# Final mixture-of-experts combine for the sample rows, spread over 128 partitions as two half-width column blocks, with its loads, overflow gather, weights and stores

A Trainium2 kernel in raw Bass, reviewed for correctness before it was run.

## The reference

~~~python
import math, functools
import jax, jax.numpy as jnp
from jax import lax
import numpy as np
D_MODEL = 1024
BATCH = 1
SEQ = 256
DEPTH = 1
DEC_BATCH = 8
DEC_SEQ = 8
PAST_LEN = 256
PAGE_SIZE = 128
MLSTM_HEADS = 4
MLSTM_HEAD_DIM = D_MODEL // MLSTM_HEADS
MLSTM_WIDTH = MLSTM_HEADS * MLSTM_HEAD_DIM
MLSTM_CHUNK = 128
FOX_HEADS = 8
FOX_HEAD_DIM = D_MODEL // FOX_HEADS
FOX_WIDTH = FOX_HEADS * FOX_HEAD_DIM
Q_BLOCK = 128
N_GROUPS = 4
EXPERTS_PER_GROUP = 8
N_EXPERTS = N_GROUPS * EXPERTS_PER_GROUP
TOP_K_IN_GROUP = 2
D_EXPERT = D_MODEL // 4
RMS_EPS = 1e-6
SPLIT_SIZES = (MLSTM_WIDTH, MLSTM_WIDTH, MLSTM_WIDTH, MLSTM_WIDTH, MLSTM_HEADS, MLSTM_HEADS,
               FOX_WIDTH, FOX_WIDTH, FOX_WIDTH, FOX_HEADS, D_MODEL, D_MODEL)
N_IN = sum(SPLIT_SIZES)
kernel_name = "hybrid_mlstm_fox_hmoe_step"
def rmsnorm(x, g):
    xf = x.astype(jnp.float32)
    y = xf * lax.rsqrt(jnp.mean(xf * xf, axis=-1, keepdims=True) + RMS_EPS)
    return (y * g.astype(jnp.float32)).astype(x.dtype)
def mlstm_chunk(carry, xs):
    C, n, m = carry
    q, k, v, ig, lf = xs
    L = q.shape[2]
    b = jnp.cumsum(lf, axis=-1)
    causal = jnp.tril(jnp.ones((L, L), dtype=bool))
    log_w = jnp.where(causal, b[..., :, None] - b[..., None, :] + ig[..., None, :], -jnp.inf)
    log_inter = b + m[..., None]
    m_t = jnp.maximum(log_inter, jnp.max(log_w, axis=-1))
    w_intra = jnp.exp(log_w - m_t[..., None])
    w_inter = jnp.exp(log_inter - m_t)
    s = jnp.einsum('bhtd,bhsd->bhts', q, k) * w_intra
    num = w_inter[..., None] * jnp.einsum('bhtd,bhde->bhte', q, C) + jnp.einsum('bhts,bhse->bhte', s, v)
    den = w_inter * jnp.einsum('bhtd,bhd->bht', q, n) + jnp.sum(s, axis=-1)
    h = num / jnp.maximum(jnp.abs(den), jnp.exp(-m_t))[..., None]
    m_new = m_t[..., -1]
    decay_state = jnp.exp(b[..., -1] + m - m_new)
    w_rows = jnp.exp(b[..., -1:] - b + ig - m_new[..., None])
    C_new = decay_state[..., None, None] * C + jnp.einsum('bhs,bhsd,bhse->bhde', w_rows, k, v)
    n_new = decay_state[..., None] * n + jnp.einsum('bhs,bhsd->bhd', w_rows, k)
    return (C_new, n_new, m_new), h
def mlstm_sequence(q, k, v, ig, lf, C0, n0, m0):
    B, H, T, Dh = q.shape
    L = MLSTM_CHUNK if T % MLSTM_CHUNK == 0 else T
    n_chunks = T // L
    def chunkify(a):
        return jnp.moveaxis(a.reshape(a.shape[:2] + (n_chunks, L) + a.shape[3:]), 2, 0)
    carry0 = (C0.astype(jnp.float32), n0.astype(jnp.float32), m0.astype(jnp.float32))
    (C, n, m), h = lax.scan(mlstm_chunk, carry0,
                            (chunkify(q), chunkify(k), chunkify(v), chunkify(ig), chunkify(lf)))
    h = jnp.moveaxis(h, 0, 2).reshape(B, H, T, Dh)
    return h, C, n, m
def fox_attention(q, k, v, F_q, F_k, q_start):
    B, T, H, Dh = q.shape
    S = k.shape[1]
    k_pos = jnp.arange(S)
    q_pos = q_start + jnp.arange(T)
    Fk_t = jnp.transpose(F_k, (0, 2, 1))
    scale = Dh ** -0.5
    def attend(blk):
        qb, Fqb, pb = blk
        s = jnp.einsum('bqhd,bkhd->bhqk', qb, k).astype(jnp.float32) * scale
        s = s + jnp.transpose(Fqb, (0, 2, 1))[..., None] - Fk_t[:, :, None, :]
        s = jnp.where(k_pos[None, :] <= pb[:, None], s, -jnp.inf)
        p = jax.nn.softmax(s, axis=-1)
        return jnp.einsum('bhqk,bkhd->bqhd', p.astype(v.dtype), v)
    if T > Q_BLOCK and T % Q_BLOCK == 0:
        nb = T // Q_BLOCK
        blocks = (jnp.moveaxis(q.reshape(B, nb, Q_BLOCK, H, Dh), 1, 0),
                  jnp.moveaxis(F_q.reshape(B, nb, Q_BLOCK, H), 1, 0),
                  q_pos.reshape(nb, Q_BLOCK))
        out = lax.map(attend, blocks)
        return jnp.moveaxis(out, 0, 1).reshape(B, T, H, Dh)
    return attend((q, F_q, q_pos))
def hierarchical_moe(h, w_router_group, b_router_group, w_router_expert, b_router_expert, w_gate, w_up, w_down):
    B, T, D = h.shape
    t = h.reshape(B * T, D)
    g_prob = jax.nn.softmax((t @ w_router_group).astype(jnp.float32) + b_router_group.astype(jnp.float32), axis=-1)
    g_p, g_idx = lax.top_k(g_prob, 1)
    g_onehot = jax.nn.one_hot(g_idx[:, 0], N_GROUPS, dtype=jnp.float32)
    e_logits = ((t @ w_router_expert).astype(jnp.float32) + b_router_expert.astype(jnp.float32)
                ).reshape(B * T, N_GROUPS, EXPERTS_PER_GROUP)
    e_in = jnp.einsum('ng,nge->ne', g_onehot, e_logits)
    e_prob = jax.nn.softmax(e_in, axis=-1)
    e_p, e_idx = lax.top_k(e_prob, TOP_K_IN_GROUP)
    e_p = e_p / jnp.sum(e_p, axis=-1, keepdims=True)
    w_group = jnp.sum(jax.nn.one_hot(e_idx, EXPERTS_PER_GROUP, dtype=jnp.float32) * e_p[..., None], axis=1) * g_p
    combine = (g_onehot[:, :, None] * w_group[:, None, :]).astype(h.dtype)
    out = jnp.zeros_like(t)
    for g in range(N_GROUPS):
        sl = slice(g * EXPERTS_PER_GROUP, (g + 1) * EXPERTS_PER_GROUP)
        hg = jax.nn.silu(jnp.einsum('nd,edf->nef', t, w_gate[sl])) * jnp.einsum('nd,edf->nef', t, w_up[sl])
        out = out + jnp.einsum('nef,efd->nd', hg * combine[:, g, :, None], w_down[sl])
    return out.reshape(B, T, D)
def hybrid_layer(x, k_past, v_past, lf_past, C0, n0, m0,
                 norm1_g, w_in, b_igate, b_fgate_mlstm, b_fgate_fox, mlstm_norm_g, q_norm_g, k_norm_g,
                 w_branch_mlstm, w_branch_fox, w_out, norm2_g, w_router_group, b_router_group,
                 w_router_expert, b_router_expert, w_gate, w_up, w_down):
    f32 = jnp.float32
    B, T, _ = x.shape
    h = rmsnorm(x, norm1_g)
    proj = h @ w_in
    bounds = np.cumsum(SPLIT_SIZES)[:-1].tolist()
    mq, mk, mv, mo, mi, mf, fq, fk, fv, ff, ga, gb = jnp.split(proj, bounds, axis=-1)
    def heads_first(a):
        return a.reshape(B, T, MLSTM_HEADS, MLSTM_HEAD_DIM).transpose(0, 2, 1, 3).astype(f32)
    q_a = heads_first(mq)
    k_a = heads_first(mk) * (MLSTM_HEAD_DIM ** -0.5)
    v_a = heads_first(mv)
    ig = (mi.astype(f32) + b_igate.astype(f32)).transpose(0, 2, 1)
    lf_a = jax.nn.log_sigmoid(mf.astype(f32) + b_fgate_mlstm.astype(f32)).transpose(0, 2, 1)
    h_a, C, n, m = mlstm_sequence(q_a, k_a, v_a, ig, lf_a, C0, n0, m0)
    h_a = rmsnorm(h_a.transpose(0, 2, 1, 3), mlstm_norm_g).reshape(B, T, MLSTM_WIDTH)
    h_a = (jax.nn.sigmoid(mo.astype(f32)) * h_a).astype(x.dtype)
    branch_a = h_a @ w_branch_mlstm
    q_b = rmsnorm(fq.reshape(B, T, FOX_HEADS, FOX_HEAD_DIM), q_norm_g)
    k_b = rmsnorm(fk.reshape(B, T, FOX_HEADS, FOX_HEAD_DIM), k_norm_g)
    v_b = fv.reshape(B, T, FOX_HEADS, FOX_HEAD_DIM)
    lf_b = jax.nn.log_sigmoid(ff.astype(f32) + b_fgate_fox.astype(f32))
    past_len = k_past.shape[1]
    k_all = jnp.concatenate([k_past.astype(k_b.dtype), k_b], axis=1)
    v_all = jnp.concatenate([v_past.astype(v_b.dtype), v_b], axis=1)
    F_all = jnp.cumsum(jnp.concatenate([lf_past.astype(f32), lf_b], axis=1), axis=1)
    o_b = fox_attention(q_b, k_all, v_all, F_all[:, past_len:], F_all, past_len)
    branch_b = o_b.reshape(B, T, FOX_WIDTH).astype(x.dtype) @ w_branch_fox
    merged = jax.nn.sigmoid(ga) * branch_a + jax.nn.sigmoid(gb) * branch_b
    x = x + merged @ w_out
    x = x + hierarchical_moe(rmsnorm(x, norm2_g), w_router_group, b_router_group,
                             w_router_expert, b_router_expert, w_gate, w_up, w_down)
    return x, k_b, v_b, lf_b, C, n, m
def setup_inputs(seed: int = 0) -> dict:
    key = jax.random.key(seed)
    ks = jax.random.split(key, 32)
    n_pages = PAST_LEN // PAGE_SIZE
    n_phys = (DEC_BATCH * n_pages * 5) // 4
    def normal(k, shape, scale=1.0, shift=0.0):
        return shift + scale * jax.random.normal(k, shape, jnp.float32)
    page_table = jax.random.permutation(ks[9], n_phys)[:DEC_BATCH * n_pages].reshape(DEC_BATCH, n_pages).astype(jnp.int32)
    return {
        "x_prompt": normal(ks[0], (BATCH, SEQ, D_MODEL)),
        "x_sample": normal(ks[1], (DEC_BATCH, DEC_SEQ, D_MODEL)),
        "cache_k": normal(ks[2], (DEPTH, n_phys, PAGE_SIZE, FOX_HEADS, FOX_HEAD_DIM)),
        "cache_v": normal(ks[3], (DEPTH, n_phys, PAGE_SIZE, FOX_HEADS, FOX_HEAD_DIM)),
        "cache_lf": jax.nn.log_sigmoid(normal(ks[4], (DEPTH, n_phys, PAGE_SIZE, FOX_HEADS), 0.5, 3.0)),
        "state_C": normal(ks[5], (DEPTH, DEC_BATCH, MLSTM_HEADS, MLSTM_HEAD_DIM, MLSTM_HEAD_DIM), 0.1),
        "state_n": normal(ks[6], (DEPTH, DEC_BATCH, MLSTM_HEADS, MLSTM_HEAD_DIM), 0.1),
        "state_m": normal(ks[7], (DEPTH, DEC_BATCH, MLSTM_HEADS), 0.5, 1.0),
        "page_table": page_table,
        "norm1_g": normal(ks[10], (DEPTH, D_MODEL), 0.05, 1.0),
        "w_in": normal(ks[11], (DEPTH, D_MODEL, N_IN), D_MODEL ** -0.5),
        "b_igate": normal(ks[12], (DEPTH, MLSTM_HEADS), 0.1),
        "b_fgate_mlstm": normal(ks[13], (DEPTH, MLSTM_HEADS), 0.5, 3.0),
        "b_fgate_fox": normal(ks[14], (DEPTH, FOX_HEADS), 0.5, 3.0),
        "mlstm_norm_g": normal(ks[15], (DEPTH, MLSTM_HEADS, MLSTM_HEAD_DIM), 0.05, 1.0),
        "q_norm_g": normal(ks[16], (DEPTH, FOX_HEAD_DIM), 0.05, 1.0),
        "k_norm_g": normal(ks[17], (DEPTH, FOX_HEAD_DIM), 0.05, 1.0),
        "w_branch_mlstm": normal(ks[18], (DEPTH, MLSTM_WIDTH, D_MODEL), MLSTM_WIDTH ** -0.5),
        "w_branch_fox": normal(ks[19], (DEPTH, FOX_WIDTH, D_MODEL), FOX_WIDTH ** -0.5),
        "w_out": normal(ks[20], (DEPTH, D_MODEL, D_MODEL), D_MODEL ** -0.5),
        "norm2_g": normal(ks[21], (DEPTH, D_MODEL), 0.05, 1.0),
        "w_router_group": normal(ks[22], (DEPTH, D_MODEL, N_GROUPS), D_MODEL ** -0.5),
        "b_router_group": normal(ks[23], (DEPTH, N_GROUPS), 0.01),
        "w_router_expert": normal(ks[24], (DEPTH, D_MODEL, N_EXPERTS), D_MODEL ** -0.5),
        "b_router_expert": normal(ks[25], (DEPTH, N_EXPERTS), 0.01),
        "w_gate": normal(ks[26], (DEPTH, N_EXPERTS, D_MODEL, D_EXPERT), D_MODEL ** -0.5),
        "w_up": normal(ks[27], (DEPTH, N_EXPERTS, D_MODEL, D_EXPERT), D_MODEL ** -0.5),
        "w_down": normal(ks[28], (DEPTH, N_EXPERTS, D_EXPERT, D_MODEL), D_EXPERT ** -0.5),
    }
def reference(x_prompt, x_sample, cache_k, cache_v, cache_lf, state_C, state_n, state_m, page_table,
              norm1_g, w_in, b_igate, b_fgate_mlstm, b_fgate_fox, mlstm_norm_g, q_norm_g, k_norm_g,
              w_branch_mlstm, w_branch_fox, w_out, norm2_g, w_router_group, b_router_group,
              w_router_expert, b_router_expert, w_gate, w_up, w_down):
    f32 = jnp.float32
    bp = x_prompt.shape[0]
    bs = x_sample.shape[0]
    n_pages = page_table.shape[1]
    past = n_pages * PAGE_SIZE
    xp, xs = x_prompt, x_sample
    kp_l, vp_l, lfp_l, Cp_l, np_l, mp_l = [], [], [], [], [], []
    ks_l, vs_l, lfs_l, Cs_l, ns_l, ms_l = [], [], [], [], [], []
    for l in range(DEPTH):
        layer_params = (norm1_g[l], w_in[l], b_igate[l], b_fgate_mlstm[l], b_fgate_fox[l], mlstm_norm_g[l],
                        q_norm_g[l], k_norm_g[l], w_branch_mlstm[l], w_branch_fox[l], w_out[l], norm2_g[l],
                        w_router_group[l], b_router_group[l], w_router_expert[l], b_router_expert[l],
                        w_gate[l], w_up[l], w_down[l])
        empty_kv = jnp.zeros((bp, 0, FOX_HEADS, FOX_HEAD_DIM), xp.dtype)
        empty_lf = jnp.zeros((bp, 0, FOX_HEADS), f32)
        C0 = jnp.zeros((bp, MLSTM_HEADS, MLSTM_HEAD_DIM, MLSTM_HEAD_DIM), f32)
        n0 = jnp.zeros((bp, MLSTM_HEADS, MLSTM_HEAD_DIM), f32)
        m0 = jnp.zeros((bp, MLSTM_HEADS), f32)
        xp, kp, vp, lfp, Cp, nstp, mp = hybrid_layer(xp, empty_kv, empty_kv, empty_lf, C0, n0, m0, *layer_params)
        k_past = cache_k[l][page_table].reshape(bs, past, FOX_HEADS, FOX_HEAD_DIM)
        v_past = cache_v[l][page_table].reshape(bs, past, FOX_HEADS, FOX_HEAD_DIM)
        lf_past = cache_lf[l][page_table].reshape(bs, past, FOX_HEADS)
        xs, kss, vss, lfss, Cs, nsts, ms = hybrid_layer(xs, k_past, v_past, lf_past,
                                                         state_C[l], state_n[l], state_m[l], *layer_params)
        kp_l.append(kp); vp_l.append(vp); lfp_l.append(lfp); Cp_l.append(Cp); np_l.append(nstp); mp_l.append(mp)
        ks_l.append(kss); vs_l.append(vss); lfs_l.append(lfss); Cs_l.append(Cs); ns_l.append(nsts); ms_l.append(ms)
    return (xp, xs,
            jnp.stack(kp_l), jnp.stack(vp_l), jnp.stack(lfp_l),
            jnp.stack(ks_l), jnp.stack(vs_l), jnp.stack(lfs_l),
            jnp.stack(Cp_l), jnp.stack(np_l), jnp.stack(mp_l),
            jnp.stack(Cs_l), jnp.stack(ns_l), jnp.stack(ms_l))
_drawn_inputs = setup_inputs
def setup_inputs(seed=0):
    import zlib
    import numpy as np
    out = dict(_drawn_inputs(seed))
    spreads = {}
    factors = {'cache_lf': 2.984,
     'q_norm_g': 3.793,
     'b_router_group': 4.434,
     'b_router_expert': 4.105,
     'mlstm_norm_g': 2.792}
    for name, (base, spread) in spreads.items():
        noise = np.random.default_rng([zlib.crc32(name.encode()), seed]).standard_normal(out[name].shape)
        drawn = base * np.exp(spread * noise) if base else spread * noise
        out[name] = __import__('jax').numpy.asarray(drawn.astype(out[name].dtype))
    for name, factor in factors.items():
        out[name] = (out[name] * factor).astype(out[name].dtype)
    return out
~~~

## The kernel before

This version passed the check below.

Parts that the change does not touch are left out, as marked.

~~~python
from contextlib import ExitStack
import concourse.bass as bass
from concourse import mybir
ALU = mybir.AluOpType
ACT = mybir.ActivationFunctionType
AX_X = mybir.AxisListType.X
F32 = mybir.dt.float32
F32R = mybir.dt.float32r
I32 = mybir.dt.int32
U32 = mybir.dt.uint32
P = 128
D = 1024
KC = D // P
TP, BS, TS = 256, 8, 8
NS = BS * TS
NT = TP + NS
TILE0 = (0, 128, 256)
ROWS = (128, 128, NS)
HM, DM = 4, 256
DE = DM + 1
HF, DF = 8, 128
PAST, PAGE = 256, 128
KEYS = PAST + TS
NPAGES = PAST // PAGE
NPHYS = BS * NPAGES * 5 // 4
NE, EPG, NG, FE = 32, 8, 4, 256
EPS = 1e-6
NEG = -1e30
CW = 256
UN = KC * CW
SECTIONS = ("mo", "mk", "mq", "mv", "ga", "gb", "fk", "fq", "fv", "bm", "bf", "out")
CPS = D // CW
LAST_ATT = (SECTIONS.index("bm") * CPS + CPS - 1, 0)
LATE = ("SB", "FP3", "FS1", "P1", "P2", "N2")
NCH = len(SECTIONS) * CPS
BY_FEATURE = ("mk", "mq", "mo", "ga", "gb", "bm", "bf")
NRING = 3
CAP = 64
SLOTS = 2 * NT
XC = SLOTS + CAP
RAW1, RAWM = 2, 12
NCIN, NCOUT = 4, 4
NY = 2
JB = 8
DIAG = TS * HF + TS
HQ = HF // 2 * TS
NO_ROW = 4096
DIAGQ = HQ + TS
def units_of(c):
    return 2 if SECTIONS[c // CPS] in BY_FEATURE else 3
def stages():
    order = [(c, u) for c in range(NCH) for u in range(units_of(c))]
    at = {cu: [] for cu in order}
    def after(section, chunk, unit, n=0):
        return at[order[order.index((CPS * SECTIONS.index(section) + chunk, unit)) + n]]
    for n in range(1, 6):
        after("mo", 0, 1, 2 * (n - 1)).append(("G", n, 0))
    for t in range(3):
        after("mq", 1 + t, 1).append(("KT", t, 0))
    for h in range(HM):
        after("mv", h, 2, 2 if h < HM - 1 else 1).append(("P2", 0, h))
        after("mv", h, 2).append(("P1", 0, h))
    after("ga", 0, 0).append(("F1", 0, 0))
    after("ga", 1, 0).append(("F2", 0, 0))
    for h in range(HM):
        after("ga", 1, 0, h).append(("P2", 1, h))
        after("ga", 0, 1, h).append(("P1", 1, h))
    after("ga", 2, 1).append(("F1", 1, 0))
    after("ga", 2, 0).append(("SA", 0, 0))
    after("ga", 3, 1).append(("F2", 1, 0))
    for h in range(HM):
        for b in range(BS):
# ... lines 73 to 100 left out
THIRD = [u == 2 for c in range(NCH) for u in range(units_of(c))]
class Steps:
    def __init__(self, eng, step):
        self.eng, self.step, self.seen = eng, step, {}
    def __call__(self, ins, event=None):
        s = event if event is not None else self.step
        self.seen[s.name] = self.seen.get(s.name, 0) + 1
        ins.then_inc(s, 1)
        self.eng.wait_ge(s, self.seen[s.name])
def hybrid_step(nc, A, O):
    AT = stages()
# ... lines 112 to 119 left out
    with ctx:
        handles = {}
        def sem(name):
            if name not in handles:
                handles[name] = ctx.enter_context(nc.semaphore(name))
            return handles[name]
        FW, RW = 33360, 19456
        fm = ctx.enter_context(nc.sbuf_tensor("fm", [P, FW], F32))
        with nc.sbuf_tensor("rm", [P, RW], F32R) as rm:
            pass
        em = ctx.enter_context(nc.sbuf_tensor("em", [P, RW], F32))
        im = ctx.enter_context(nc.sbuf_tensor("im", [P, 56 + NE * JB + NE], I32))
# ... lines 132 to 137 left out
        bank = [ctx.enter_context(nc.psum_tensor(f"bank{b}", [P, 512], F32)) for b in range(8)]
        y_rows = nc.dram_tensor("y_rows", [6 * P, D], F32).ap()
        y_crowd = nc.dram_tensor("y_crowd", [NE * JB * CAP, D], F32).ap()
        x1_dram = nc.dram_tensor("x1_rows", [P, 3, D], F32).ap()
        top = [0]
        def take(n):
            top[0] += n
            assert top[0] <= FW, top[0]
            return fm[:, top[0] - n:top[0]]
        def cube(ap, a):
# ... lines 148 to 181 left out
        Cin.append(cube(fm[:, at:at + 2 * DE], 2))
        assert at + 2 * DE <= base_gb + 2 * D + 2 * HM * DE
        Cout = [cube(take(2 * DE), 2) for _ in range(2)] + \
            [cube(fm[:, base_gb + KC * NT + 2 * DE * i:base_gb + KC * NT + 2 * DE * (i + 1)], 2) for i in range(NCOUT - 2)]
        W = take(3 * HM * P).rearrange("p (t h s) -> p t h s", t=3, h=HM)
# ... lines 187 to 189 left out
        SW = [take(128) for _ in range(2)]
# ... lines 191 to 219 left out
        sS, Pp, PT, Ps, qms = take(384), take(384), take(384), take(320), take(HF * DIAGQ)
        assert top[0] <= base_att + 6 * D
        top[0] = base_att
        xr = cube(take(3 * D), 3)
# ... lines 224 to 229 left out
        xs = cube(take(KC * XC), KC)
        base_yrow = top[0]
        y_area = take(D)
        yrow = [y_area[CAP * i:CAP * (i + 1), :] for i in range(NY)]
        top[0] = base_masks
        act_g = hact = [take(FE) for _ in range(2)]
        htp = [cube(take(2 * CAP), 2) for _ in range(2)]
        top[0] = base_masks + CW
        iota, wr = take(SLOTS), take(KC * 36)
        top[0] = base_yrow
        squares = fm[:, base_yrow:base_yrow + D]
        wr3 = cube(wr, KC)
        lg = cube(take(3 * 36), 3)
        base_rt = top[0]
        gl8, gtop, gidx, el8, etop, eidx = (cube(take(24), 3) for _ in range(6))
        ghot, gexp, picks = cube(take(12), 3), cube(take(12), 3), cube(take(6), 3)
        scal, place = [take(3) for _ in range(6)], cube(take(6), 3)
        gap, second, wsum, wden, most = (take(3) for _ in range(5))
        esel = cube(take(96), 3)
        hot = [cube(take(96), 3) for _ in range(2)]
        chosen, rank = cube(take(96), 3), cube(take(96), 3)
        offs, cnts = take(NE), take(NE)
        assert top[0] <= FW
        blkf = cube(low, NE)
        top[0] = base_raw + 7 * UN
        xe = cube(take(3 * D), 3)
        gat = [take(D) for _ in range(6)]
        row_of = small[:, 84:90]
        at_rank = [fm[:, base_masks + CW + SLOTS + CAP * i:base_masks + CW + SLOTS + CAP * (i + 1)] for i in range(6)]
        pair = [(cube(rm[:, 4096 * i:4096 * i + UN], KC), cube(rm[:, 4096 * i + UN:4096 * (i + 1)], KC))
                for i in range(2)]
        R1, R2 = 8192, 8192 + 2 * KC * NT
        r1 = [cube(rm[:, R1 + i * KC * NT:R1 + (i + 1) * KC * NT], KC) for i in range(2)]
        r2 = [cube(rm[:, R2 + i * KC * NT:R2 + (i + 1) * KC * NT], KC) for i in range(2)]
        samp = cube(rm[:, R2 + 2 * KC * NT:R2 + 2 * KC * NT + KC * P], KC)
        halves = {q: em[:, q:q + UN] for q in (0, UN, 2 * UN, 3 * UN, 8192, 8192 + UN, 13312, 13312 + UN, 13312 + 2 * UN)}
        slot = [halves[8192], halves[8192 + UN], rawm[2], rawm[3], rawm[4], rawm[0], rawm[1],
                halves[13312], halves[13312 + UN], halves[13312 + 2 * UN]] + rawm[5:12] + \
               [halves[q * UN] for q in range(4)]
        NSLOT = len(slot)
        pack = [cube(em[:, 12288 + 512 * i:12288 + 512 * (i + 1)], KC) for i in range(2)]
        h2s = [cube(rm[:, 3072 * i:3072 * (i + 1)], 3) for i in range(2)]
        onehot = cube(rm[:, 6144:6144 + 3 * SLOTS], 3)
        wts = cube(dec8[:, 0:6], 3)
        wgs = [cube(rm[:, R2 + 128 * i:R2 + 128 * (i + 1)], KC) for i in range(2)]
        def kM(t, h):
            return kM01[:, t, DM * h:DM * (h + 1)] if t < 2 else kM2[0:NS, DM * h:DM * (h + 1)]
        def vx(t, h, w=DE):
            return vx01[:, t, h, 0:w] if t < 2 else vx2[0:NS, h, 0:w]
        def diag(ap, n=HF):
            return ap.rearrange("p (b x) -> p b x", x=DIAG)[:, :, 0:TS]
        def diag_q(ap):
# ... lines 282 to 318 left out
        def _(sp):
# ... lines 320 to 347 left out
                v, j = order[n]
                sp.dma_start(slot[n % NSLOT], A["w_moe"][3 * v + j]).then_inc(landed(v, j)[0], 16)
            for n in range(3 * NE):
                if n == 0:
                    sp.wait_ge(sem("unit_full"), units(first("out"))[0])
                elif n == 2:
                    sp.wait_ge(sem("m_split"), KC)
                    sp.wait_ge(sem("samp_hi"), 1 + KC)
                elif n in (5, 6):
                    sp.wait_ge(sem("split_done"), NCH - 1 + n - 5)
                elif n == 7:
                    sp.wait_ge(sem("x1_full"), 1)
                elif n == 12:
                    sp.wait_ge(sem("x1_stored"), 16)
                    sp.wait_ge(sem("x_squared"), 6)
                    sp.wait_ge(sem("h2_full"), 3)
                elif n == 13:
                    sp.wait_ge(sem("router_words"), 1)
                elif n == 17:
                    sp.wait_ge(sem("sorted_full"), 2 * KC)
                elif n >= NSLOT:
                    sp.wait_ge(sem("e_used"), n - NSLOT + 1 if n < 3 * NE - 1 else unit(NE - 8, 2) + 1)
                load(n)
            sp.wait_ge(sem("e_used"), 3 * NE - NSLOT + 2)
            sp.dma_start(xe, x1_dram).then_inc(sem("xe_in"), 16)
            def crowd():
                sp.wait_ge(sem("xe_in"), 16)
                with sp.Fori(0, NE) as e:
                    for j in range(JB):
                        sp.wait_ge(sem("c_free"), e * JB + j + 1)
                        for i in range(3):
                            sp.dma_start(crowd_w[i], A["w_moe"][bass.ds(e * 3 + i, 1)].rearrange("a p w -> (a p) w"))\
                                .then_inc(c_in, 16)
            for u in range(NY):
                sp.wait_ge(sem(f"e_y_stored{u}"), (NE - u + NY - 1) // NY * 16)
            for t in range(3):
                r = ROWS[t]
                for k in range(2):
                    sp.dma_start(gat[2 * t + k][0:r, :], y_rows[P * (3 * k + t):P * (3 * k + t) + r, :])\
                        .then_inc(sem(f"rows_of_y{t}"), 16)
            either(sp, crowd, sp.nop)
            for t in range(3):
                sp.wait_ge(sem("y_done"), t + 1)
                if t < 2:
                    sp.dma_start(O["y_prompt"][:, t, :], xe[:, t, :]).then_inc(sem("y_out"), 16)
                else:
                    sp.dma_start(O["y_sample"], xe[0:NS, t, :]).then_inc(sem("y_out"), 16)
            sp.wait_ge(sem("y_out"), 48)
        @block.gpsimd
        def _(pool):
            g = Steps(pool, sem("pool_step"))
            def tri(dst, n, value, fillv, pattern, cm, base=0, op=ALU.is_ge):
                g(nc.gpsimd.affine_select(out=dst, in_=dst, compare_op=op, fill=fillv, base=base,
                                          pattern=pattern, channel_multiplier=cm))
            def const(dst, v):
                g(nc.gpsimd.memset(dst, v))
            const(ident, 0.0)
            tri(ident, 128, 0, 1.0, [[-1, 128]], 1, op=ALU.not_equal)
            nc.gpsimd.memset(small[:, 95:96], 0.0).then_inc(sem("consts"), 1)
            for dst, inside, fillv, pat, cm, base in (
                    (upto, 1.0, 0.0, [[1, 128]], -1, 0),
                    (maskT, 0.0, NEG, [[1, 128]], -1, 0),
                    (mask, 0.0, NEG, [[-1, 128]], 1, 0),
                    (after, 1.0, 0.0, [[-1, 128]], 1, -1),
                    (before, 1.0, 0.0, [[1, 128]], -1, -1),
                    (last, 1.0, 0.0, [[0, 128]], 1, -127),
                    (negs[:, 0:128], -1.0, 0.0, [[1, 128]], -1, 0)):
                const(dst, inside)
                tri(dst, 128, 0, fillv, pat, cm, base)
            const(ones, 1.0)
            const(negs[:, 128:256], -1.0)
            def blocks(dst, n, fillv):
# ... lines 420 to 509 left out
                             allow_small_or_imprecise_dtypes=True), sem("iota_ready"))
            pool.wait_ge(sem("x1_full"), 1)
            pool.dma_start(x1_dram, x1).then_inc(sem("x1_stored"), 16)
            def packed(v):
                place = pool.value_load(off_i[:, v:v + 1], min_val=0, max_val=SLOTS)
                if v >= 2:
                    pool.wait_ge(sem("e_used"), unit(v - 2, 1) + 1)
                nc.gpsimd.tensor_copy(pack[v % 2], xs[:, :, bass.ds(place, CAP)]).then_inc(sem("e_packed"), 1)
            def run_experts():
                pool.wait_ge(sem("e_packed"), 1)
                packed(1)
                pool.wait_ge(sem("rows_ready"), 1)
                for v in range(NE):
                    if v + 2 < NE:
                        packed(v + 2)
                    pool.wait_ge(sem("e_y_left"), v + 1)
                    pool.wait_ge(sem("e_y_right"), v + 1)
                    pool.indirect_dma_start(y_rows, bass.IndirectOffsetOnAxis(ap=row_i[:, v:v + 1].bitcast(U32), axis=0),
                                            yrow[v % NY], None, bounds_check=6 * P - 1, oob_is_err=False)\
                        .then_inc(sem(f"e_y_stored{v % NY}"), 16)
                for u in range(NY):
                    pool.wait_ge(sem(f"e_y_stored{u}"), (NE - u + NY - 1) // NY * 16)
            def gather(rows, places):
                for t in range(3):
                    pool.wait_ge(sem(f"rows_of_y{t}"), 32)
                    for k in range(2):
                        idx = places[0:ROWS[t], 2 * t + k:2 * t + k + 1].bitcast(U32)
                        pool.indirect_dma_start(gat[2 * t + k][0:ROWS[t], :], None, rows,
                                                bass.IndirectOffsetOnAxis(ap=idx, axis=0)).then_inc(sem("gathered"), 16)
            pool.wait_ge(sem("xs_ready"), 1)
            run_experts()
            nc.gpsimd.memset(small[0:1, 93:94], 0.0).then_inc(sem("blocks_stored"), 1)
            def crowd():
                nc.gpsimd.memset(small[0:1, 92:93], 0.0).then_inc(sem("c_free"), 1)
                with pool.Fori(0, NE) as e:
                    for j in range(JB):
                        n = e * JB + j
                        place = pool.value_load(blk_i[:, bass.ds(n, 1)], min_val=0, max_val=SLOTS)
                        pool.wait_ge(sem("c_free"), n + 1)
                        nc.gpsimd.tensor_copy(pack[0], xs[:, :, bass.ds(place, CAP)]).then_inc(sem("e_packed"), 1)
                        pool.wait_ge(sem("e_y_left"), n + NE + 1)
                        pool.wait_ge(sem("e_y_right"), n + NE + 1)
                        pool.dma_start(y_crowd[bass.ds(n * CAP, CAP), :], yrow[0]).then_inc(sem("e_y_stored0"), 16)
                        pool.wait_ge(sem("e_y_stored0"), n * 16 + (NE + NY - 1) // NY * 16 + 16)
                        nc.gpsimd.tensor_tensor(small[0:1, 92:93], small[0:1, 93:94], small[0:1, 93:94], ALU.add)\
                            .then_inc(sem("c_free"), 1)
                gather(y_crowd, crowd_i)
            either(pool, crowd, pool.nop)
            pool.wait_ge(sem("stored"), 16 * 5)
            pool.wait_ge(sem("k_stored"), 16 * 2)
            pool.wait_ge(sem("v_stored"), 16 * 2)
            for i in range(NCOUT):
                pool.wait_ge(sem(f"cout_out{i}"), 16 * (HM * BS // NCOUT))
        @block.scalar
        def _(act):
            s = Steps(act, sem("act_step"))
            A_ = nc.scalar.activation
# ... lines 567 to 684 left out
            def SA(st):
# ... lines 686 to 690 left out
                for k in range(2):
                    s(A_(kw[n % 2][NS * k:NS * (k + 1), 0:P], kM(2, h)[:, P * k:P * (k + 1)], ACT.Copy,
                         scale=ew[0:NS, 2, 8 + h:9 + h]), sem("kw_ready") if k else None)
            def SB(st):
                _, h, b = st
# ... lines 696 to 828 left out
        def _(dve):
            s = Steps(dve, sem("dve_step"))
            v = nc.vector
            TT, TSC, STT, CP = v.tensor_tensor, v.tensor_scalar, v.scalar_tensor_tensor, v.tensor_copy
# ... lines 833 to 849 left out
            for t in range(3):
                r = ROWS[t]
                s(STT(xt[0:r, t, :], xt[0:r, t, :], small[0:r, 9 + t:10 + t], g1row[0:r, :], ALU.mult, ALU.mult),
                  sem("xn"))
            for n in range(6):
                t, half = n // 2, n % 2
                dve.wait_ge(sem("xT_hi"), n + 1)
                r = ROWS[t]
                w = (slice(None), slice(4 * half, 4 * half + 4), slice(TILE0[t], TILE0[t] + r))
                s(TT(r1[1][w], cube(bank[3 + n % 2][:, :], 4)[:, :, 0:r], r1[0][w], ALU.subtract), sem("xT_free"))
            s(CP(wgs[0], cube(wg, KC)))
# ... lines 861 to 870 left out
            s(TT(gin[0:NS, 2, :], bank[7][0:NS, NT + 32:NT + 48], bias16[0:NS, :], ALU.add))
            s(TSC(cum, gin[:, :, 4:16], -1.0, None, ALU.mult))
            s(TT(cum, cum, gin[:, :, 4:16], ALU.max), sem("gate_abs"))
            dve.wait_ge(sem("gate_acts"), 1)
            s(TSC(cum, gin[:, :, 4:16], 0.0, None, ALU.min))
            s(TT(lf, cum, lf, ALU.subtract), sem("gates_out"))
            s(TSC(lfn[0:NS, :].rearrange("p (h t) -> p h t", t=TS),
                  lf[0:NS, 2, HM:HM + HF].unsqueeze(2).broadcast_to([NS, HF, TS]), -1.0, None, ALU.mult))
            s(v.tensor_reduce(maskHT[0:NS, :], mask8[0:NS, :].rearrange("p (b t) -> p t b", t=TS), AX_X, ALU.max),
              sem("lfn_ready"))
# ... lines 881 to 889 left out
            def minus_diagonals(t):
                r = ROWS[t]
                s(TSC(small[0:r, 12:16], mtop[0:r, t, 0:HM], -1.0, None, ALU.mult))
                diagonals(t, small[0:r, 12:16])
            def G(st):
# ... lines 895 to 924 left out
                if n == 4:
# ... lines 926 to 931 left out
                    for t in range(3):
                        r = ROWS[t]
                        s(TT(ew[0:r, t, 0:4], mprev[0:r, t, :], mtop[0:r, t, 0:HM], ALU.subtract))
                        s(TSC(ew[0:r, t, 4:8], mtop[0:r, t, HM:8], -1.0, None, ALU.mult))
                        s(TT(ew[0:r, t, 8:12], aa[0:r, t, :], lastv[0:r, t, 0:HM], ALU.subtract))
                        s(TT(ew[0:r, t, 12:16], mprev[0:r, t, :], lastv[0:r, t, 0:HM], ALU.subtract))
# ... lines 938 to 960 left out
            def P2(st):
# ... lines 962 to 971 left out
                for k, b in enumerate((6, 7)):
# ... lines 973 to 975 left out
                    else:
                        done(STT(Cx[:, h, k, :], Cx[:, h, k, :], ew[:, 1, 12 + h:13 + h], bank[b][:, 0:DE],
                                 ALU.mult, ALU.add), b)
                s(v.memset(small[0:1, 94:95], 0.0), sem("cx_done"))
            def F1(st):
# ... lines 981 to 983 left out
                d = num[0:r, :, DM]
                s(TSC(small[0:r, 28:32], d, -1.0, None, ALU.mult))
                s(TT(small[0:r, 28:32], small[0:r, 28:32], d, ALU.max))
                s(TT(small[0:r, 28:32], small[0:r, 28:32], ew[0:r, t, 4:8], ALU.max))
# ... lines 988 to 994 left out
                for h in range(HM):
                    s(TSC(num[0:r, h, 0:DM], num[0:r, h, 0:DM], small[0:r, 44 + h:45 + h], None, ALU.mult),
                      sem("num_normed"))
            def F2(st):
                t = st[1]
                r = ROWS[t]
                for i, b in enumerate((6, 7)):
                    got(st, b)
                    w = (slice(None), slice(4 * i, 4 * i + 4), slice(TILE0[t], TILE0[t] + r))
                    done(TT(cube(hv, 4)[:, :, 0:r], cube(bank[b][:, :], 4)[:, :, 0:r], sgm[w], ALU.mult), b)
                    s(v.memset(small[0:1, 94:95], 0.0), sem("hv_full"))
# ... lines 1006 to 1020 left out
            def SB(st):
# ... lines 1022 to 1025 left out
                for k, bk in enumerate((6, 7)):
                    got(st, bk)
                    done(STT(Cout[n % NCOUT][:, k, :], Cin[n % NCIN][:, k, :], dec8[:, HM * b + h:HM * b + h + 1],
                             bank[bk][:, 0:DE], ALU.mult, ALU.add), bk)
                s(v.memset(small[0:1, 94:95], 0.0), sem("cout_full"))
                if b == BS - 1:
# ... lines 1032 to 1034 left out
                    got(st, 4)
                    done(STT(num[0:NS, h, :], inter[0:NS, :], ew[0:NS, 2, h:h + 1], bank[4][0:NS, 0:DE],
                             ALU.mult, ALU.add), 4)
                    s(v.memset(small[0:1, 94:95], 0.0), sem("num_full"))
                    s(v.memset(small[0:1, 94:95], 0.0), sem("inter_used"))
            def N1(st):
# ... lines 1041 to 1051 left out
                if n == 0:
                    dve.wait_ge(sem("rows_in"), 32)
                    s(TSC(gq, gq, DF ** -0.5, None, ALU.mult))
                g = (gk, gq)[w][0:r, :].unsqueeze(1).broadcast_to([r, HF, DF])
                s(TT(x3, x3, g, ALU.mult), sem("k_normed" if w == 0 else "q_normed"))
            def FP1(st):
# ... lines 1058 to 1066 left out
                s(v.tensor_reduce(small[:, 41:42], sS[:, 128:384], AX_X, ALU.max))
                s(TSC(small[:, 42:44], small[:, 40:42], -1.0, None, ALU.mult), sem("fp_max"))
                dve.wait_ge(sem("fp_exp"), h + 1)
                s(v.reciprocal(small[:, 46:48], small[:, 44:46]))
                s(TSC(Pp[:, 0:128], Pp[:, 0:128], small[:, 46:47], None, ALU.mult))
                s(TSC(Pp[:, 128:384], Pp[:, 128:384], small[:, 47:48], None, ALU.mult), sem("fp_prob"))
            def FP3(st):
                h = st[1]
# ... lines 1075 to 1077 left out
            def FS0(st):
# ... lines 1079 to 1081 left out
                else:
                    pe_past(("FS1", b - 1, 0))
                new = slice(TP + TS * b, TP + TS * (b + 1))
                s(CP(KTc[:, :, PAST:KEYS], fkT[:, :, new]))
                s(CP(diag_q(qms), fqT[:, :, new]))
                dve.wait_ge(sem("keys_in"), 16 * 2 * NPAGES * (b + 1))
                w = slice(2 * (b % 2), 2 * (b % 2) + 2)
                s(CP(lfe[:, w, :].rearrange("p j (h t) -> p j h t", t=TS),
                     lfp[:, w, :].unsqueeze(3).broadcast_to([P, 2, HF, TS])), sem("fs_ready"))
            def FS1(st):
# ... lines 1092 to 1095 left out
                s(v.tensor_reduce(small[0:q, 70:71], bank[3][0:q, 0:KEYS], AX_X, ALU.max))
                s(TSC(small[0:q, 71:72], small[0:q, 70:71], -1.0, None, ALU.mult))
                if b >= 1:
                    pe_past(("FS2", b - 1, 0))
# ... lines 1100 to 1103 left out
                s(v.reciprocal(small[0:q, 75:76], small[0:q, 74:75]))
                s(TSC(Ps[0:q, :], Ps[0:q, :], small[0:q, 75:76], None, ALU.mult), sem("fs_prob"))
            def FS2(st):
                b = st[1]
# ... lines 1108 to 1129 left out
            def evac(c, u):
# ... lines 1131 to 1133 left out
                if sec == "mo":
                    dve.wait_ge(sem("unit_free_a"), n0 + u + 1)
                    s(TSC(sgm[:, j, :], sgm[:, j, :], mg[:, j:j + 1], None, ALU.mult))
                b = (n0 + u) % NRING
                if u == 2 and sec != "out":
# ... lines 1139 to 1150 left out
                else:
                    r = ROWS[u]
                    if cc == 0 and u == 0:
                        dve.wait_ge(sem("rows_in"), 16 * 7)
                        dve.wait_ge(sem("v_stored"), 32)
                        s(v.memset(x1[NS:P, 2, :], 0.0))
                    w = slice(CW * cc, CW * (cc + 1))
                    if u == 2:
                        dve.wait_ge(sem("low_taken"), n_low(c) + 1)
# ... lines 1160 to 1193 left out
            def h2_low(t):
                r = ROWS[t]
                dve.wait_ge(sem("h2_hi"), t + 1)
                s(STT(h2s[1][:, t, :] if t < 2 else h2s[0][NS:2 * NS, t, :], h2[0:r, t, :], small[0:r, 9 + t:10 + t], h2s[0][0:r, t, :], ALU.mult, ALU.subtract),
                  sem("h2_split"))
            dve.wait_ge(sem("router_full"), 1)
            for t in range(3):
                r = ROWS[t]
                s(STT(lg[0:r, t, :], bank[5][0:r, 36 * t:36 * (t + 1)], small[0:r, 9 + t:10 + t], rb36[0:r, :],
                      ALU.mult, ALU.add))
            s(CP(gl8[:, :, 0:NG], lg[:, :, 0:NG]))
# ... lines 1205 to 1222 left out
            for k in range(2):
                s(STT(picks[:, :, k], gidx[:, :, 0], float(EPG), eidx[:, :, k], ALU.mult, ALU.add))
                s(TT(hot[k], iota[:, 0:NE].unsqueeze(1).broadcast_to([P, 3, NE]),
                     picks[:, :, k:k + 1].broadcast_to([P, 3, NE]), ALU.is_equal))
# ... lines 1227 to 1244 left out
            for t in range(3):
                s(TSC(onehot[:, t, :], iota, place[:, t, 0:1], None, ALU.is_equal))
                s(STT(onehot[:, t, :], iota, place[:, t, 1:2], onehot[:, t, :], ALU.is_equal, ALU.add),
                  sem("onehot"))
                if t == 0:
# ... lines 1250 to 1252 left out
            s(v.tensor_reduce(wsum, gexp, AX_X, ALU.add))
            s(TSC(wden, second, 1.0, None, ALU.add))
            s(TT(wsum, wsum, wden, ALU.mult))
            s(v.reciprocal(wts[:, :, 0], wsum))
            s(TT(wts[:, :, 1], wts[:, :, 0], second, ALU.mult))
            crowd3 = crowd_i.rearrange("p (t k) -> p t k", t=3)
            for k in range(2):
                s(STT(crowd3[:, :, k], picks[:, :, k], float(JB * CAP), scal[3 * k], ALU.mult, ALU.add))
            s(CP(flag_i, most[0:1, 0:1]))
            s(CP(off_i, offs[0:1, :]))
# ... lines 1263 to 1278 left out
            dve.wait_ge(sem("router_full"), 4)
            s(TSC(row_i, bank[6][0:CAP, 0:NE], float(NO_ROW), None, ALU.add), sem("rows_ready"))
            def take_y(v):
                dve.wait_ge(sem("e_used"), unit(v, 2) + 1)
                if v >= NY:
                    dve.wait_ge(sem(f"e_y_stored{v % NY}"), 16 * (v // NY))
                CP(yrow[v % NY][:, D // 2:D], bank[4 + v % 2][CAP:2 * CAP, :]).then_inc(sem("e_y_right"), 1)
            for e in range(NE):
                dve.wait_ge(sem("e_silu"), e + 1)
                TT(hact[e % 2][0:CAP, :], bank[e % 2][CAP:2 * CAP, 0:FE], act_g[e % 2][CAP:2 * CAP, :], ALU.mult)\
                    .then_inc(sem("e_hact"), 1)
                if e >= 1:
                    take_y(e - 1)
                dve.wait_ge(sem("e_hT_full"), e + 1)
                CP(htp[e % 2], cube(bank[2 + e % 2][:, 0:2 * CAP], 2)).then_inc(sem("e_hT"), 1)
            take_y(NE - 1)
            def crowd():
                with dve.Fori(0, NE) as e:
                    for j in range(JB):
                        dve.wait_ge(sem("e_silu"), e * JB + j + NE + 1)
                        TT(hact[0][0:CAP, :], bank[0][CAP:2 * CAP, 0:FE], act_g[0][CAP:2 * CAP, :], ALU.mult)\
                            .then_inc(sem("e_hact"), 1)
                        dve.wait_ge(sem("e_hT_full"), e * JB + j + NE + 1)
                        CP(htp[0], cube(bank[2][:, 0:2 * CAP], 2)).then_inc(sem("e_hT"), 1)
                        dve.wait_ge(sem("e_used"), (e * JB + j) * 2 + 3 * NE + 2)
                        CP(yrow[0][:, D // 2:D], bank[4][CAP:2 * CAP, :]).then_inc(sem("e_y_right"), 1)
                dve.wait_ge(sem("xe_in"), 16)
                dve.wait_ge(sem("gathered"), 16 * 6)
            either(dve, crowd, dve.nop)
            dve.wait_ge(sem("xe_in"), 16)
            for t in range(3):
                r = ROWS[t]
                dve.wait_ge(sem(f"rows_of_y{t}"), 32)
                for k in range(2):
                    s(STT(xe[0:r, t, :], gat[2 * t + k][0:r, :], wts[0:r, t, k:k + 1], xe[0:r, t, :], ALU.mult, ALU.add),
                      sem("y_done") if k else None)
        @block.tensor
        def _(pe):
            mm = nc.tensor.matmul
            n_act = units(SECTIONS.index("bm") * CPS)[0]
            def claim(st, b):
                if fill[st, b]:
                    pe.wait_ge(sem(f"bank_free{b}"), fill[st, b])
            def full(ins, b):
                ins.then_inc(sem(f"bank_full{b}"), 1)
            def dense(c, u):
                sec, cc = SECTIONS[c // CPS], c % CPS
                if u == 0:
                    pe.wait_ge(sem("split_done"), c + 1)
                hi, lo = pair[c % 2]
                x = r1 if sec not in ("bm", "out") else r2
                if u == 0 and c == 0:
                    pe.wait_ge(sem("xT_free"), 6)
                if u == 0 and sec == "bm" and cc == 0:
                    pe.wait_ge(sem("ha_split"), 6)
                if u == 0 and sec == "bf" and cc == 0:
                    pe.wait_ge(sem("o_split"), KC)
                n0, n = units(c)
                m = n0 + u - NRING
# ... lines 1338 to 1437 left out
            def scores(b, c, h):
                r, w = ROWS[c], slice(TILE0[c], TILE0[c] + ROWS[c])
                for k in range(2):
                    ins = mm(bank[b][0:r, 0:r], kT[:, 2 * h + k, w], qT[:, 2 * h + k, w], start=(k == 0), stop=(k == 1))
# ... lines 1442 to 1480 left out
            def SB(st):
# ... lines 1482 to 1496 left out
                for k, bk in enumerate((6, 7)):
                    claim(st, bk)
                    rows = slice(NS * k, NS * (k + 1))
                    full(mm(bank[bk][:, 0:DE], kwm[n % 2][rows, 0:P], vx2[rows, h, :], start=True, stop=True), bk)
            def N2(st):
                _, w, t = st
# ... lines 1503 to 1534 left out
            def FS1(st):
# ... lines 1536 to 1539 left out
                claim(st, 3)
                top, bottom = slice(0, HQ), slice(HQ, 2 * HQ)
                for h in range(HF // 2):
                    for rows, g in ((top, h), (bottom, h + HF // 2)):
                        mm(bank[3][rows, 0:KEYS], of_head(qms, g), KTc[:, g, :], start=(h == 0), stop=False,
                           skip_group_check=True)
                l0, l1 = lfe[:, 2 * (b % 2), :], lfe[:, 2 * (b % 2) + 1, :]
                for w, l, m in ((slice(0, P), l0, after), (slice(0, P), l1, ones), (slice(P, 2 * P), l1, after)):
                    for rows in (top, bottom):
                        mm(bank[3][rows, w], l[:, rows], m, start=False, stop=False, skip_group_check=True)
                for rows in (top, bottom):
                    ins = mm(bank[3][rows, PAST:KEYS], lfn[:, rows], upto8[:, TS * b:TS * (b + 1)],
                             start=False, stop=True, skip_group_check=True)
                full(ins, 3)
# ... lines 1554 to 1561 left out
            def FS3(st):
# ... lines 1563 to 1569 left out
                for h in range(HF // 2):
                    for j in range(3):
                        for i in range(2):
                            g = h + HF // 2 * i
                            w = slice(DF * g, DF * (g + 1))
                            ins = mm(bank[4][HQ * i:HQ * (i + 1), 0:DF], of_head(PTm[:, j, :], g),
                                     Vc[b % 2][:, j, w] if j < 2 else fv[:, 2, w],
# ... lines 1577 to 1639 left out
            for n in range(2 * KC):
# ... lines 1641 to 1651 left out
                ins.then_inc(sem("sorted_full"), 1)
            def gate_up(b, x, gate, up, between=None):
                g, u = cube(gate, KC), cube(up, KC)
                for k in range(KC):
# ... lines 1656 to 1667 left out
            def down(b, hT, weight):
# ... lines 1669 to 1673 left out
                return ins
            def start(v, between=None):
                pe.wait_ge(sem("e_packed"), v + 1)
                if v >= 2:
# ... lines 1678 to 1718 left out
def kernel(**inputs):
# ... lines 1720 to 1733 left out
    xp = x["x_prompt"][0]
    state = np.concatenate([x["state_C"][0], x["state_n"][0][..., None]], axis=-1)
    arrays = {
        "x_prompt": by_partition(xp), "x_sample": x["x_sample"].reshape(NS, D),
# ... lines 1738 to 1752 left out
    outs = {
        "y_prompt": (P, 2, D), "y_sample": (NS, D), "k_prompt": (P, 2, D), "v_prompt": (P, 2, D),
        "lf_prompt": (P, 2, HF), "k_sample": (NS, D), "v_sample": (NS, D), "lf_sample": (NS, HF),
        "C_prompt": (P, HM, 2, DE), "m_prompt": (1, HM), "C_sample": (BS, HM, P, 2, DE), "m_sample": (BS, HM),
    }
    nc = bacc.Bacc("TRN2", target_bir_lowering=False, num_devices=1)
    A = {k: nc.dram_tensor(f"in_{k}", v.shape, mybir.dt.from_np(v.dtype), kind="ExternalInput").ap()
         for k, v in arrays.items()}
    O = {k: nc.dram_tensor(f"out_{k}", s, F32, kind="ExternalOutput").ap() for k, s in outs.items()}
    hybrid_step(nc, A, O)
    r = run_bass_kernel_spmd(nc, [{f"in_{k}": v for k, v in arrays.items()}], core_ids=[0])
    o = {k: r.results[0][f"out_{k}"] for k in outs}
    def rows(a, *shape):
        return np.ascontiguousarray(a.transpose(1, 0, 2)).reshape(shape)
    Cp = np.ascontiguousarray(o["C_prompt"].transpose(1, 2, 0, 3)).reshape(1, 1, HM, DM, DE)
    Cs = np.ascontiguousarray(o["C_sample"].transpose(0, 1, 3, 2, 4)).reshape(1, BS, HM, DM, DE)
    return (rows(o["y_prompt"], 1, TP, D), o["y_sample"].reshape(BS, TS, D),
            rows(o["k_prompt"], 1, 1, TP, HF, DF), rows(o["v_prompt"], 1, 1, TP, HF, DF),
            rows(o["lf_prompt"], 1, 1, TP, HF),
# ... lines 1772 to 1776 left out
~~~

## The change

The 64 sample rows used to be combined at full width on 64 partitions. The change puts their left 512 columns on partitions 0 to 63 and their right 512 columns on partitions 64 to 127, so each vector instruction for the third tile handles half as many elements per partition. The loads of `xe` and `gat` and the store of `y_sample` are split by `SIDES`, and the routing weights are copied to the upper partitions. When an expert overflows, the gather lands in `crowd_s`, and the vector engine folds it into the same half-width layout.

~~~diff
--- before.py
+++ after.py
@@ -44,8 +44,9 @@
 JB = 8
 DIAG = TS * HF + TS
 HQ = HF // 2 * TS
 NO_ROW = 4096
+SIDES = [(slice(NS * i, NS * (i + 1)), slice(D // 2 * i, D // 2 * (i + 1))) for i in range(2)]
 DIAGQ = HQ + TS
 def units_of(c):
     return 2 if SECTIONS[c // CPS] in BY_FEATURE else 3
 def stages():
@@ -253,8 +254,10 @@
         blkf = cube(low, NE)
         top[0] = base_raw + 7 * UN
         xe = cube(take(3 * D), 3)
         gat = [take(D) for _ in range(6)]
+        crowd_s = [take(D)[0:NS, :] for _ in range(2)]
+        assert top[0] <= base_yrow
         row_of = small[:, 84:90]
         at_rank = [fm[:, base_masks + CW + SLOTS + CAP * i:base_masks + CW + SLOTS + CAP * (i + 1)] for i in range(6)]
         pair = [(cube(rm[:, 4096 * i:4096 * i + UN], KC), cube(rm[:, 4096 * i + UN:4096 * (i + 1)], KC))
                 for i in range(2)]
@@ -368,32 +371,38 @@
                 elif n >= NSLOT:
                     sp.wait_ge(sem("e_used"), n - NSLOT + 1 if n < 3 * NE - 1 else unit(NE - 8, 2) + 1)
                 load(n)
             sp.wait_ge(sem("e_used"), 3 * NE - NSLOT + 2)
-            sp.dma_start(xe, x1_dram).then_inc(sem("xe_in"), 16)
+            sp.dma_start(xe[:, 0:2, :], x1_dram[:, 0:2, :]).then_inc(sem("xe_in"), 16)
+            for rows, w in SIDES:
+                sp.dma_start(xe[rows, 2, 0:D // 2], x1_dram[0:NS, 2, w]).then_inc(sem("xe_in"), 16)
             def crowd():
-                sp.wait_ge(sem("xe_in"), 16)
+                sp.wait_ge(sem("xe_in"), 16 * 3)
                 with sp.Fori(0, NE) as e:
                     for j in range(JB):
                         sp.wait_ge(sem("c_free"), e * JB + j + 1)
                         for i in range(3):
                             sp.dma_start(crowd_w[i], A["w_moe"][bass.ds(e * 3 + i, 1)].rearrange("a p w -> (a p) w"))\
                                 .then_inc(c_in, 16)
             for u in range(NY):
                 sp.wait_ge(sem(f"e_y_stored{u}"), (NE - u + NY - 1) // NY * 16)
-            for t in range(3):
-                r = ROWS[t]
+            for t in range(2):
                 for k in range(2):
-                    sp.dma_start(gat[2 * t + k][0:r, :], y_rows[P * (3 * k + t):P * (3 * k + t) + r, :])\
+                    sp.dma_start(gat[2 * t + k], y_rows[P * (3 * k + t):P * (3 * k + t + 1), :])\
                         .then_inc(sem(f"rows_of_y{t}"), 16)
+            for k in range(2):
+                for rows, w in SIDES:
+                    sp.dma_start(gat[4 + k][rows, 0:D // 2], y_rows[P * (3 * k + 2):P * (3 * k + 2) + NS, w])\
+                        .then_inc(sem("rows_of_y2"), 16)
             either(sp, crowd, sp.nop)
             for t in range(3):
                 sp.wait_ge(sem("y_done"), t + 1)
                 if t < 2:
                     sp.dma_start(O["y_prompt"][:, t, :], xe[:, t, :]).then_inc(sem("y_out"), 16)
                 else:
-                    sp.dma_start(O["y_sample"], xe[0:NS, t, :]).then_inc(sem("y_out"), 16)
-            sp.wait_ge(sem("y_out"), 48)
+                    for rows, w in SIDES:
+                        sp.dma_start(O["y_sample"][:, w], xe[rows, t, 0:D // 2]).then_inc(sem("y_out"), 16)
+            sp.wait_ge(sem("y_out"), 16 * 4)
         @block.gpsimd
         def _(pool):
             g = Steps(pool, sem("pool_step"))
             def tri(dst, n, value, fillv, pattern, cm, base=0, op=ALU.is_ge):
@@ -530,12 +539,12 @@
                 for u in range(NY):
                     pool.wait_ge(sem(f"e_y_stored{u}"), (NE - u + NY - 1) // NY * 16)
             def gather(rows, places):
                 for t in range(3):
-                    pool.wait_ge(sem(f"rows_of_y{t}"), 32)
+                    pool.wait_ge(sem(f"rows_of_y{t}"), 32 if t < 2 else 64)
                     for k in range(2):
                         idx = places[0:ROWS[t], 2 * t + k:2 * t + k + 1].bitcast(U32)
-                        pool.indirect_dma_start(gat[2 * t + k][0:ROWS[t], :], None, rows,
+                        pool.indirect_dma_start(gat[2 * t + k] if t < 2 else crowd_s[k], None, rows,
                                                 bass.IndirectOffsetOnAxis(ap=idx, axis=0)).then_inc(sem("gathered"), 16)
             pool.wait_ge(sem("xs_ready"), 1)
             run_experts()
             nc.gpsimd.memset(small[0:1, 93:94], 0.0).then_inc(sem("blocks_stored"), 1)
@@ -1301,17 +1310,21 @@
                         dve.wait_ge(sem("e_hT_full"), e * JB + j + NE + 1)
                         CP(htp[0], cube(bank[2][:, 0:2 * CAP], 2)).then_inc(sem("e_hT"), 1)
                         dve.wait_ge(sem("e_used"), (e * JB + j) * 2 + 3 * NE + 2)
                         CP(yrow[0][:, D // 2:D], bank[4][CAP:2 * CAP, :]).then_inc(sem("e_y_right"), 1)
-                dve.wait_ge(sem("xe_in"), 16)
+                dve.wait_ge(sem("xe_in"), 16 * 3)
                 dve.wait_ge(sem("gathered"), 16 * 6)
+                for k in range(2):
+                    for rows, w in SIDES:
+                        s(CP(gat[4 + k][rows, 0:D // 2], crowd_s[k][:, w]))
             either(dve, crowd, dve.nop)
-            dve.wait_ge(sem("xe_in"), 16)
+            dve.wait_ge(sem("xe_in"), 16 * 3)
+            s(CP(wts[NS:P, 2, :], wts[0:NS, 2, :]))
             for t in range(3):
-                r = ROWS[t]
-                dve.wait_ge(sem(f"rows_of_y{t}"), 32)
+                n = D if t < 2 else D // 2
+                dve.wait_ge(sem(f"rows_of_y{t}"), 32 if t < 2 else 64)
                 for k in range(2):
-                    s(STT(xe[0:r, t, :], gat[2 * t + k][0:r, :], wts[0:r, t, k:k + 1], xe[0:r, t, :], ALU.mult, ALU.add),
+                    s(STT(xe[:, t, 0:n], gat[2 * t + k][:, 0:n], wts[:, t, k:k + 1], xe[:, t, 0:n], ALU.mult, ALU.add),
                       sem("y_done") if k else None)
         @block.tensor
         def _(pe):
             mm = nc.tensor.matmul
~~~

## The check

The check is the build for the chip, then a run in the instruction-level simulator with its race detector on. The run must end, and the outputs must be finite and agree with the reference within bounds. The ways it can end:

A. it passes
B. a data race: two accesses to the same memory (SBUF, PSUM or DRAM) that nothing orders, a PSUM bank conflict among them
C. a semaphore race: a wait that different increments can meet, or an increment or clear that is not ordered with a wait and can change what the wait sees
D. deadlock or hang: instructions wait on each other for ever, whether the build finds the cycle, the simulator stops, or the run times out
E. NaN or inf turns up in an output or on the way
F. wrong values: finite, but they differ from the reference by more than the check allows
G. a read of memory that was never written or still holds another tile's data, or an access out of bounds
H. the build refuses the kernel: no space, an operand or instruction that the hardware rules do not allow, or a check of the builder such as low-precision accumulation
I. the chip stops the program with an error

## The review, before the run

**Step semaphore of the vector engine across the branch (least trust).** `Steps.__call__` counts while the program is built: `self.seen[s.name] = self.seen.get(s.name, 0) + 1`, then `ins.then_inc(s, 1)`, then `self.eng.wait_ge(s, self.seen[s.name])`. The waits are therefore absolute numbers fixed at trace time.

The new code places `s(CP(gat[4 + k][rows, 0:D // 2], crowd_s[k][:, w]))` inside `crowd()`, which is one arm of `either(dve, crowd, dve.nop)`. Two values of `k` times two `SIDES` make four calls, and each adds one to `seen["dve_step"]`. The arm is traced whether or not it is taken at run time. The other arm is only `dve.nop`, which adds nothing to `dve_step`.

Let N be the count before the branch.
- Taken arm: the semaphore reaches N+4. The following `s(CP(wts[NS:P, 2, :], wts[0:NS, 2, :]))` raises it to N+5 and waits for N+5. This works.
- Untaken arm: the semaphore is still N. The same copy raises it to N+1 and then waits for N+5. Only this engine's own later steps increment `dve_step`, and they sit behind the wait, so it never returns.

In the visible code of the version before, no `s(...)` or `g(...)` stands inside a `crowd()`. Those bodies use bare `.then_inc` on named semaphores, so trace-time and run-time counts agreed. `either` receives the engine and two callables but not the `Steps` object. Its body is not shown, but the call gives it no evident way to compensate.

**Which arm runs.** There are 320 tokens with two picks each, so 640 picks over 32 experts, or about 20 each, against `CAP = 64`. After scaling, the router biases are only about 0.04, while the logits spread by about 1. An expert above 64 is very unlikely, so the `dve.nop` arm runs. The vector engine then stops before any `y_done`, and SP waits for ever at `sp.wait_ge(sem("y_done"), t + 1)`.

**Other semaphore counts.**
- `xe_in`: three DMAs give 48. The visible waits in SP's crowd, DVE's crowd and the DVE tail are all `16 * 3`.
- `rows_of_y0` and `rows_of_y1`: 32 each. `rows_of_y2`: four DMAs give 64. Pool and DVE wait for 64.
- `y_out`: two prompt and two sample stores give 64, waited as `16 * 4`.
- Each shared count is waited at its full total, so overlapping DMA completions cannot meet a wait early. The Trainium skill's DMA page says that only the full count means the data has landed.

**Buffers.**
- `xe` is loaded after `e_used >= 3 * NE - NSLOT + 2`. With `NSLOT` = 21 this is 77. If the raw slots are contiguous, as the layout suggests, `xe` overlays `rawm[7]` and `rawm[8]`, whose last loads are 75 and 76. Both have been used by then.
- `gat` is loaded after all `e_y_stored{u}`, so the experts are finished.
- `crowd_s` is written only by the overflow gather, after Pool's crowd loop, and read after `gathered` reaches 96. Its space is bounded by `assert top[0] <= base_yrow`. The base addresses are hidden, so a small build risk remains.
- `wts` was written on all partitions by stepped instructions. The copy to partitions 64 to 127 is stepped as well.

**Shapes and layout.** `xe[rows, 2, 0:512]`, `y_rows[..., w]` and `O["y_sample"][:, w]` are all [64, 512] and use the same `SIDES` pairing. The weight for partition 64+p equals that for p. The tile-2 multiply reads only columns 0 to 511, which the two loads fill on all 128 partitions. The cross-partition copies start at 0 or 64, a shift the kernel already uses in `take_y`.

**PSUM and numerics.** No bank is touched by the change, and the arithmetic per element is the same.

Chances: A 5%, B 2%, C 2%, D 85%, E 1%, F 1%, G 1%, H 3%, I 0%.

Forecast: D

## The result

The version deadlocked.

~~~text
DeadlockException: Deadlock detected!
simulate(): machine quiescent with 5 timeline(s) still parked — deadlock:
  core 0 I-11744: parked on SemWait { wait: SyncWait { sync_type: semaphore, id: 97, ant_name: Some("barrier_Pool_Activation_PE_DVE_SP_release"), wait_mode: sem_ge_imm, wait_value: Some(1), wait_reg: None }, receive_overhead_ns: 4 }
  core 0 I-11746: parked on SemWait { wait: SyncWait { sync_type: semaphore, id: 97, ant_name: Some("barrier_Pool_Activation_PE_DVE_SP_release"), wait_mode: sem_ge_imm, wait_value: Some(1), wait_reg: None }, receive_overhead_ns: 12 }
  core 0 I-11752: parked on SemWait { wait: SyncWait { sync_type: semaphore, id: 96, ant_name: Some("barrier_Pool_Activation_PE_DVE_SP_gather"), wait_mode: sem_ge_imm, wait_value: Some(4), wait_reg: None }, receive_overhead_ns: 8 }
  core 0 I-453: parked on SemWait { wait: SyncWait { sync_type: semaphore, id: 143, ant_name: Some("y_done"), wait_mode: sem_ge_imm, wait_value: Some(1), wait_reg: None }, receive_overhead_ns: 0 }
  core 0 I-6270: parked on SemWait { wait: SyncWait { sync_type: semaphore, id: 229, ant_name: Some("dve_step"), wait_mode: sem_ge_imm, wait_value: Some(286), wait_reg: None }, receive_overhead_ns: 11 }
  Core 0: DVE waits for an instruction of its own.
  The program has branches, so an instruction said to be still to come may never run.
  Core 0: DVE is stuck at I-6270 (EventSemaphore, just before kernel.py:1326): dve_step (Sem229) is 282 and must be >= 286. DVE I-6271 (TensorScalarPtr, kernel.py:1326) would add 1, but comes 1 instruction after this wait, on the same engine; 2 more instructions would add to it.
  Core 0: SP is stuck at I-453 (DMACopy, kernel.py:400): y_done (Sem143) is 0 and must be >= 1. DVE I-6273 (TensorScalarPtr, kernel.py:1326) would add 1, but comes 2 instructions after I-6270, where DVE is stuck; 2 more instructions would add to it.
  Core 0: ACT is stuck at I-11744 (EventSemaphore): barrier_Pool_Activation_PE_DVE_SP_release (Sem97) is 0 and must be >= 1. PL I-11753 (EventSemaphore) would add 4, but comes 1 instruction after I-11752, where PL is stuck.
  Core 0: PL is stuck at I-11752 (EventSemaphore): barrier_Pool_Activation_PE_DVE_SP_gather (Sem96) is 2 and must be >= 4. SP I-11749 (Drain, just after kernel.py:403) would add 1, but comes 5 instructions after I-453, where SP is stuck; 1 more instruction would add to it.
  Core 0: PE is stuck at I-11746 (EventSemaphore): barrier_Pool_Activation_PE_DVE_SP_release (Sem97) is 0 and must be >= 1. PL I-11753 (EventSemaphore) would add 4, but comes 1 instruction after I-11752, where PL is stuck.
~~~

## The repair

A later version passed the same check. Against the failing version:

~~~diff
--- before.py
+++ after.py
@@ -1309,19 +1309,20 @@
                             .then_inc(sem("e_hact"), 1)
                         dve.wait_ge(sem("e_hT_full"), e * JB + j + NE + 1)
                         CP(htp[0], cube(bank[2][:, 0:2 * CAP], 2)).then_inc(sem("e_hT"), 1)
                         dve.wait_ge(sem("e_used"), (e * JB + j) * 2 + 3 * NE + 2)
                         CP(yrow[0][:, D // 2:D], bank[4][CAP:2 * CAP, :]).then_inc(sem("e_y_right"), 1)
                 dve.wait_ge(sem("xe_in"), 16 * 3)
                 dve.wait_ge(sem("gathered"), 16 * 6)
                 for k in range(2):
                     for rows, w in SIDES:
-                        s(CP(gat[4 + k][rows, 0:D // 2], crowd_s[k][:, w]))
+                        CP(gat[4 + k][rows, 0:D // 2], crowd_s[k][:, w]).then_inc(sem("gathered"), 1)
+                dve.wait_ge(sem("gathered"), 16 * 6 + 4)
             either(dve, crowd, dve.nop)
             dve.wait_ge(sem("xe_in"), 16 * 3)
             s(CP(wts[NS:P, 2, :], wts[0:NS, 2, :]))
             for t in range(3):
                 n = D if t < 2 else D // 2
                 dve.wait_ge(sem(f"rows_of_y{t}"), 32 if t < 2 else 64)
                 for k in range(2):
                     s(STT(xe[:, t, 0:n], gat[2 * t + k][:, 0:n], wts[:, t, k:k + 1], xe[:, t, 0:n], ALU.mult, ALU.add),
                       sem("y_done") if k else None)
~~~

## Why

**The fault.** `Steps.__call__` mixes build-time and run-time counting. It does `self.seen[s.name] = self.seen.get(s.name, 0) + 1` while the program is being built, attaches `ins.then_inc(s, 1)`, and then emits `self.eng.wait_ge(s, self.seen[s.name])`. The wait value is a constant, and the helper's own increments meet it only if every one counted so far also executes.

The change put `s(CP(gat[4 + k][rows, 0:D // 2], crowd_s[k][:, w]))` inside the vector engine's `crowd()`. That function is one arm of `either(dve, crowd, dve.nop)`. Two values of `k` times two entries of `SIDES` give four calls, so `seen["dve_step"]` grows by 4 at build time. The other arm adds nothing.

**The arithmetic.** The message says `dve_step (Sem229) is 282 and must be >= 286`. The step after the branch is `s(CP(wts[NS:P, 2, :], wts[0:NS, 2, :]))`. If `dve_step` stands at 281 before the branch and the arm is skipped, this copy raises it to 282. The builder had counted 281 + 4 + 1 = 286. The shortfall of 4 is exactly the four copies in the arm, so the arm was not taken.

The tool names I-6271 and counts two more instructions that would also add to the semaphore. They match the three `k == 0` combine steps of tiles 0, 1 and 2. Even if they ran, they would bring it only to 285, and they stand behind the wait.

**The order of the stall.** On DVE, the wait I-6270 comes first. The combine instruction I-6273, which raises `y_done`, comes after it. On SP, the prompt store at kernel.py:400 waits for `y_done` to reach 1. SP therefore waits for DVE, and DVE waits for increments of its own in an arm that was passed over.

The barrier's gather semaphore, on which Pool waits, is at 2 of 4. The tool names SP's Drain and one further instruction as still to add; that further one fits DVE's arrival. ACT and PE wait for Pool's release. None of these three is a cause, and no cycle between engines is needed.

**The repair.** Two lines do the work.
- `CP(gat[4 + k][rows, 0:D // 2], crowd_s[k][:, w]).then_inc(sem("gathered"), 1)` takes the four copies out of the `Steps` count. The copy of `wts` now waits for 282 on either path, and with the arm skipped it reaches 282.
- `dve.wait_ge(sem("gathered"), 16 * 6 + 4)` stands inside the arm. It keeps the combine from reading `gat[4]` and `gat[5]` before the copies have finished. The earlier wait for `16 * 6` has already consumed all six gathers. The four write disjoint regions and need no waits between them.

This is a cure, because the build-time and run-time counts of `dve_step` now agree on both paths. The second line is not needed to end this hang.

The split loads and stores, the `SIDES` slices, the buffer `crowd_s`, the wait values 48 and 64 and the copied weights are unchanged in the version that passed. They have nothing to do with the fault.

**Not settled.** The body of `either` is left out. The overflow arm was skipped in the failing run, and no run shown proves that it was ever taken. Its correctness after the repair is not established; no run of it is shown.

## On a chip

It would hang on a chip as well whenever the overflow arm is skipped, because the wait for 286 is a constant and nothing left to run ahead of it raises `dve_step`. This rests on the code and on the Trainium skill's "Debugging Trainium Hangs" page, which lists unsatisfiable semaphore waits as a cause of kernel hangs; no chip run is shown.

## The review in hindsight

The review was right. The deciding step was reading `Steps` as a build-time counter ("The waits are therefore absolute numbers fixed at trace time") and then following both arms of `either` with one symbol: "raises it to N+1 and then waits for N+5". With N = 281 this is the 282 and 286 of the message.

The second step that mattered was deciding which arm runs. With the arm taken the counts agree, so the forecast depended on the load: 640 picks over 32 experts, about 20 each against `CAP = 64`. The exact shortfall of 4 confirms that the arm was skipped.

It also used the older code well: the visible `crowd()` bodies use bare `.then_inc` on named semaphores and never the step helper. The unseen body of `either` was stated as a limit and not assumed away. The stall of SP at `y_done` was predicted too.

## What to carry to other kernels

When a helper counts semaphore increments while the program is built and waits on the absolute total, no call to it on a semaphore that is waited on after the join may sit in an arm that can be skipped, unless the other arm adds the same amount by increments that the helper does not count; calls to the helper in both arms would be counted twice. For every change that moves or adds instructions under a run-time branch, write the semaphore's value after each arm and compare both with the first wait after the join. Inside such an arm, one safe choice is a semaphore of its own whose waits all lie within the arm, with a wait at its end so that later readers on that engine are ordered. A passing run tests only the arm that it took.
